# A change to a kernel

A Trainium2 kernel in raw Bass. Each change is traced through the code before it is run; then its result is given, and at the end why.

## The inputs

From the reference program:

~~~python
D_MODEL = 2048
BATCH = 1
SEQ = 256
DEPTH = 1
DEC_BATCH = 8
DEC_SEQ = 16
PAST_LEN = 128
CHUNK = 64
HEAD_DIM = 128
FOX_HEADS = 8
FOX_WIDTH = FOX_HEADS * HEAD_DIM
GDN_HEADS = 8
GDN_DK = 128
GDN_DV = 128
GDN_QK_WIDTH = GDN_HEADS * GDN_DK
GDN_V_WIDTH = GDN_HEADS * GDN_DV
GDN_CONV_CH = 2 * GDN_QK_WIDTH + GDN_V_WIDTH
CONV_W = 4
MIX_WIDTH = FOX_WIDTH + GDN_V_WIDTH
IN_SPLITS = (FOX_WIDTH, FOX_WIDTH, FOX_WIDTH, FOX_HEADS,
             GDN_QK_WIDTH, GDN_QK_WIDTH, GDN_V_WIDTH, GDN_HEADS, GDN_HEADS, GDN_V_WIDTH)
IN_COLS = sum(IN_SPLITS)
QBLK = 128
D_FF = ((8 * D_MODEL + 3 * 256 - 1) // (3 * 256)) * 256
DEEPNORM_ALPHA = (2 * DEPTH) ** 0.25
DEEPNORM_BETA = (8 * DEPTH) ** -0.25
FGATE_BIAS_MEAN = 2.0
DT_MIN = 0.001
DT_MAX = 0.1
LN_EPS = 1e-5
RMS_EPS = 1e-6
L2_EPS = 1e-6
kernel_name = 'hybrid_fox_gdn_streaming_encoder_step'
~~~

The reference program's inputs, by name, type and shape:

~~~text
x_prompt: float32 [1, 256, 2048]
x_sample: float32 [8, 16, 2048]
cache_fox_k: float32 [1, 8, 128, 8, 128]
cache_fox_v: float32 [1, 8, 128, 8, 128]
cache_fox_logf: float32 [1, 8, 128, 8]
state_gdn: float32 [1, 8, 8, 128, 128]
state_gdn_conv: float32 [1, 8, 3, 3072]
ln_in_g: float32 [2048]
ln_in_b: float32 [2048]
w_in: float32 [1, 2048, 7192]
fox_f_bias: float32 [1, 8]
fox_norm_w: float32 [1, 128]
gdn_conv_w: float32 [1, 4, 3072]
gdn_a_log: float32 [1, 8]
gdn_dt_bias: float32 [1, 8]
gdn_norm_w: float32 [1, 128]
w_out: float32 [1, 2048, 2048]
ln_mix_g: float32 [1, 2048]
ln_mix_b: float32 [1, 2048]
ffn_w_gate: float32 [1, 2048, 5632]
ffn_w_up: float32 [1, 2048, 5632]
ffn_w_down: float32 [1, 5632, 2048]
ln_ffn_g: float32 [1, 2048]
ln_ffn_b: float32 [1, 2048]
~~~

## The kernel

This version passes the check below. Parts that the changes do not touch are left out, as marked.

~~~python
from contextlib import ExitStack
import numpy as np
import concourse.bass as bass
from concourse import mybir
F32 = mybir.dt.float32
F32R = mybir.dt.float32r
I32 = mybir.dt.int32
ALU = mybir.AluOpType
ACT = mybir.ActivationFunctionType
AX = mybir.AxisListType.X
P = 128
D = 2048
TT = 3
TOK = TT * P
HEADS = 8
HD = 128
NB = 8
NQ = 16
DFF = 5632
KD = D // P
CW = 512
# ... lines 22 to 27 left out
TAP = 4
# ... lines 29 to 76 left out
LOW = 3
LEVELS = 7
BLOCK = 1 << LOW
GROUPS = P // BLOCK
SQUARE = 32
F_OWN = 14
ROWS = 2 * 3 * 8 + 8 * 8
FIRST_LATER = 5
FIRST_TURN_LATER = 2
WARM_IN = 20
G_OWN = 27
G_READ = 17
G_NSS = 5
STORE_AT = 12
MOVE_AT = (12, 15)
MOVED_AT = (29, 35, 41)
X_WHOLE_AT, X_WHOLE_STEP = 20, 6
EARLY = 4
EARLY_TURN_AT = 8
OUT_STORE_AT = 26
# ... lines 97 to 107 stand in the diff
C_OWN = C_SAME + P
NC = C_OWN + BLOCK
def constants():
    i = np.arange(P)
    row, col = i[:, None], i[None, :]
    same = row // NQ == col // NQ
    c = np.zeros((P, NC), np.float32)
    c[:, C_ID:C_ID + P] = row == col
    c[:, C_ONE:C_ONE + P] = 1
    c[:, C_LP:C_LP + P] = row <= col
    c[:, C_LS:C_LS + P] = (row <= col) & same
    c[:, C_UP:C_UP + P] = row > col
    c[:, C_US:C_US + P] = (row > col) & same
    c[:, C_MP + P:C_MP + 2 * P] = np.where(col <= row, 0, NEG)
    c[:, C_MS + P:C_MS + 2 * P] = np.where((col <= row) & same, 0, NEG)
    for n in range(STEPS):
        s = 1 << LOW + n
        above = (row // (2 * s) == col // (2 * s)) & (row // s % 2 == 0) & (col // s % 2 == 1)
        c[:, C_LV + n * P:C_LV + (n + 1) * P] = above
    c[:, C_SAME:C_SAME + P] = row // BLOCK == col // BLOCK
    c[:, C_OWN:C_OWN + BLOCK] = row % BLOCK == col[:, 0:BLOCK]
# ... lines 129 to 132 left out
        self.program, self.at = program, next(program)
# ... lines 134 to 136 left out
def encoder_layer(nc, x_prompt, x_sample, cache_k, cache_v, cache_logf, state_gdn, state_conv, ln_in_g, ln_in_b,
# ... lines 138 to 143 left out
    def sem(name):
        if name not in sems:
            sems[name] = top.enter_context(nc.semaphore(name))
        return sems[name]
# ... lines 148 to 153 left out
        return sem(next(name for name, steps in GATE_STEPS.items() if step in steps))
    def gate_count(step):
        return next(steps.index(step) + 1 for steps in GATE_STEPS.values() if step in steps)
    def pool_wait(pool, event, value):
        pool.wait_ge(event, value)
        pool.sem_inc(sem("pool_waited"), 1)
    def sb(ctx, name, shape, dt=F32):
        return ctx.enter_context(nc.sbuf_tensor(name, shape, dt))
    with top:
# ... lines 163 to 170 left out
        bank = [top.enter_context(nc.psum_tensor(f"bank{n}", [P, 512], F32)) for n in range(8)]
# ... lines 172 to 190 left out
        def plain_parts(w, row, c0, slot, dmas=1):
# ... lines 192 to 274 left out
        def rsqrt_rough(y, x, tmp, after):
            after(nc.vector.tensor_scalar(y.bitcast(I32), x.bitcast(I32), -0.5, float(0x5F3759DF), ALU.mult, ALU.add))
            after(nc.vector.tensor_tensor(tmp, y, y, ALU.mult))
            after(nc.vector.scalar_tensor_tensor(out=tmp, in0=tmp, scalar=-0.5, in1=x, op0=ALU.mult, op1=ALU.mult))
            after(nc.vector.scalar_tensor_tensor(out=y, in0=tmp, scalar=1.5, in1=y, op0=ALU.add, op1=ALU.mult))
        def rsqrt_refined(y, x, tmp, after):
            c = 0.375 ** 0.5
            after(nc.vector.tensor_tensor(tmp, y, y, ALU.mult))
            after(nc.vector.scalar_tensor_tensor(out=tmp, in0=tmp, scalar=c, in1=x, op0=ALU.mult, op1=ALU.mult))
            after(nc.vector.scalar_tensor_tensor(out=tmp, in0=tmp, scalar=-1.25 / c, in1=tmp, op0=ALU.add,
                                                 op1=ALU.mult))
            after(nc.vector.scalar_tensor_tensor(out=y, in0=tmp, scalar=1.875, in1=y, op0=ALU.add, op1=ALU.mult))
        def rsqrt(y, x, tmp, after):
            rsqrt_rough(y, x, tmp, after)
            rsqrt_refined(y, x, tmp, after)
# ... lines 290 to 313 left out
        def ln_unit_act(q):
            x = ln_quarter(q, 0)
            nc.scalar.activation(x, x, ACT.Identity, scale=rstd[:, 0:1], bias=shift[:, 0:1])\
# ... lines 317 to 338 left out
        def ln_val_act(act, norm, k, xt, gbc):
# ... lines 340 to 342 left out
            nc.scalar.activation(xt[:, k % 2, :], bank[6 + k % 2][:, 0:TOK], ACT.Identity,
                                 scale=gbc[:, 0, k:k + 1], bias=gbc[:, 1, k:k + 1]).then_inc(sem("n_val"), 1)
# ... lines 345 to 352 left out
        def early_unit(eng, t, q):
            x = ln_quarter(q, t)
            if t < TT - 1:
                nc.scalar.activation(x, x, ACT.Identity, scale=rstd[:, t:t + 1], bias=shift[:, t:t + 1])\
# ... lines 357 to 368 left out
        def early_val_act(act, t, xt, gbc):
            act.wait_ge(sem("n_ps"), KD + t + 1)
            for k in range(EARLY):
                nc.scalar.activation(xt[:, t, k * P:(k + 1) * P], EARLY_BANK[t][:, k * P:(k + 1) * P], ACT.Identity,
                                     scale=gbc[:, 0, k:k + 1], bias=gbc[:, 1, k:k + 1]).then_inc(sem("n_val"), 1)
# ... lines 374 to 384 left out
        def act_block(act, g0, i, per, mixer, evac, width=CW):
# ... lines 386 to 394 left out
        def dve_block(dve, g0, i, per, mixer, width=CW):
# ... lines 396 to 402 left out
        with mid:
# ... lines 404 to 425 left out
            gbuf = sb(mid, "gbuf", [P, TT, CW])
            with ExitStack() as ctx:
# ... lines 428 to 449 left out
                def start_pool(pool):
                    pool.dma_start(ident, const_in[:, C_ID:C_ID + P]).then_inc(sem("consts"), 16)
                    nc.gpsimd.memset(gbias[:], 0.0).then_inc(sem("bias_zero"), 1)
                    pool_wait(pool, sem("bias_zero"), 1)
                    pool_wait(pool, sem("x_in2_1"), 16)
# ... lines 455 to 536 left out
            b3, b4, b5, b6, b7 = bank[3:8]
# ... lines 538 to 546 left out
            def pairs():
                return [(a, j, slice(32 * j, 32 * j + 32)) for a in range(2) for j in range(4)]
            def per_token(x, h, n=TT):
                return x[:, 0:n, bass.ds(h, 1)].broadcast_to([P, n, HD])
            with ExitStack() as ctx:
# ... lines 552 to 585 left out
                def gates_pe(pe):
# ... lines 587 to 591 left out
                    def sums(col, pairs):
                        for j, (l, r) in enumerate(pairs):
                            ins = nc.tensor.matmul(sums_ps[:, col:col + r.free_size()], l, r,
                                                   start=(j == 0), stop=(j == len(pairs) - 1))
# ... lines 596 to 607 left out
                def gates_act(act):
# ... lines 609 to 611 left out
                    nc.scalar.activation(mag[:], mag[:], ACT.Exp, scale=-1.0).then_inc(gate_event("emag"), 1)
                    act.wait_ge(gate_event("emag"), gate_count("emag"))
                    nc.scalar.activation(mag[:], mag[:], ACT.Ln, bias=1.0).then_inc(gate_event("lnmag"), 1)
                def beta_act(act):
                    nc.scalar.activation(beta[:], gate[:, :, 16:24], ACT.Tanh, scale=0.5).then_inc(gate_event("tanhb"), 1)
# ... lines 617 to 665 left out
                def fox_pe(pe, h, first=False):
                    later = FIRST_LATER if first else 0
                    def W(name):
                        pe.wait_ge(sem(name), h + 1)
                    yield 2
                    pe.wait_ge(sem("acc_free"), TT * (h + 1))
                    for t in range(TT):
                        last = nc.tensor.transpose(b3[:, t * P:(t + 1) * P], fbuf[:, t, 0:HD], ident)
# ... lines 674 to 678 left out
                    def key_rows():
                        W("f_col")
                        for n, c in enumerate((ncol[:, 0:1].broadcast_to([P, P]), ncol[:, 1:2].broadcast_to([P, P]),
                                               nrep[:], ncol[:, 2:3].broadcast_to([P, P]))):
                            last = nc.tensor.transpose(b7[:, n * P:(n + 1) * P], c, ident)
# ... lines 684 to 694 left out
                    nc.tensor.matmul(b3[:, 0:2 * P], qT[:, P:2 * P], kT[:, 0:2 * P], start=True, stop=True)
                    nc.tensor.matmul(b3[:, 2 * P:3 * P], qT[:, 0:P], kT[:, 0:P], start=True, stop=True)\
# ... lines 697 to 700 left out
                    for a, j, c in pairs():
# ... lines 702 to 710 left out
                    nc.tensor.transpose(b7[:, 0:P], sc[:, 2, 0:P], ident).then_inc(sem("f_pT_ps1"), 1)
# ... lines 712 to 720 left out
                    for a, j, c in pairs():
# ... lines 722 to 726 left out
                    for t in range(TT):
                        last = nc.tensor.transpose(b3[:, t * P:(t + 1) * P], fo[:, t, :], ident)
# ... lines 729 to 731 left out
                def fox_act(act, h, first=False):
                    later = FIRST_LATER if first else 0
                    def W(name):
                        act.wait_ge(sem(name), h + 1)
# ... lines 736 to 740 left out
                    nc.scalar.activation(qT, b3[:, 0:TOK], ACT.Copy, scale=SCALE)
                    act.wait_ge(sem("zeros"), 1)
                    nc.scalar.activation(by_parity(qm[:]), of_parity(b3[:, 2 * P:TOK]), ACT.Copy, scale=SCALE)\
# ... lines 744 to 763 left out
                    nc.scalar.activation(mixF_hi[:, bass.ds(h, 1), :], b3[:, 0:TOK].unsqueeze(1), ACT.Copy, scale=nwf[:])\
                        .then_inc(sem("f_mix_hi"), 1)
                def fox_dve(dve, h, first=False):
                    later = FIRST_LATER if first else 0
                    def W(name):
                        dve.wait_ge(sem(name), h + 1)
                    own = [0]
                    def after(ins):
                        own[0] += 1
                        ins.then_inc(sem("f_own"), 1)
                        dve.wait_ge(sem("f_own"), F_OWN * h + own[0])
# ... lines 775 to 793 left out
                    if first:
# ... lines 795 to 806 left out
                        key_rows = tiles(b7[:, :], 4)
# ... lines 808 to 815 left out
                    nc.vector.scalar_tensor_tensor(
                        out=sc[:, 1, :], in0=b3[:, 0:2 * P], scalar=cfox[:, 1, bass.ds(h, 1)],
                        in1=fb[:, 1:3, :].rearrange("p a c -> p (a c)"), op0=ALU.add, op1=ALU.add)
                    nc.vector.scalar_tensor_tensor(
                        out=sc[:, 0, 0:P], in0=b3[:, 2 * P:3 * P], scalar=cfox[:, 0, bass.ds(h, 1)],
# ... lines 821 to 823 left out
                    after(nc.vector.scalar_tensor_tensor(
# ... lines 825 to 832 left out
                    for n, op in ((0, ALU.mult), (1, ALU.add)):
                        after(nc.vector.tensor_tensor(
# ... lines 835 to 840 left out
                    nc.vector.tensor_copy(by_parity(pm[:]), of_parity(b7[:, 0:P])).then_inc(sem("f_pT1"), 1)
# ... lines 842 to 846 left out
                    after(last)
# ... lines 848 to 851 left out
                    after(last)
                    after(nc.vector.tensor_scalar(fss[:], fss[:], 1.0 / HD, 1e-6, ALU.mult, ALU.add))
                    yield 32 + later
                    rsqrt(frs[:], fss[:], pol[:], after)
# ... lines 856 to 860 left out
                    nc.vector.scalar_tensor_tensor(
                        out=mixF_lo[:, bass.ds(h, 1), :], in0=b3[:, 0:TOK].unsqueeze(1), scalar=nwf[:],
# ... lines 863 to 872 left out
                def gdn_evac(act, h, t):
                    wait_acc(act, "acc", HEADS + h, t, G_GDN + NP_IN * (h + 1))
                    nc.scalar.activation(gbuf[:, t, :], bank[t][:, :], ACT.Copy).then_inc(sem("acc_free"), 1)
# ... lines 876 to 885 left out
                def fox_pool(pool):
# ... lines 887 to 905 left out
                    def store(h, last):
                        pool_wait(pool, sem("acc_free"), TT * (h + 1))
# ... lines 908 to 913 left out
                        if not last:
                            pool_wait(pool, sem("f_kcT1"), h + 1)
                            load_keys(h + 1)
                            pool_wait(pool, sem("f_fb"), h + 1)
                            load_rows(h + 1)
                            pool_wait(pool, sem("f_o_ps"), h + 1)
                            load_cache(vc, cache_v, h + 1, "vc_in")
                    pool_wait(pool, sem("n_ps"), 4)
                    load_keys(0)
                    load_cache(vc, cache_v, 0, "vc_in")
                    pool_wait(pool, gate_event("lf_ready"), gate_count("lf_ready"))
# ... lines 925 to 928 left out
                    pool_wait(pool, sem("f_neg"), 2)
                    pool.dma_start(rows.rearrange("(r p) -> r p", p=P), negT[0:ROWS, :]).then_inc(sem("rows_out"), 16)
                    pool_wait(pool, sem("rows_out"), 16)
# ... lines 932 to 934 left out
                    pool_wait(pool, sem("f_stored"), 64 * HEADS)
                    pool_wait(pool, sem("lf_stored"), 32)
# ... lines 937 to 959 left out
            with ExitStack() as ctx:
# ... lines 961 to 969 left out
                oq = cv[:, 2, :].rearrange("p (t c) -> p t c", t=TT)
                R, vn, nv = (work_a[:, (3 + n) * TOK:(4 + n) * TOK].rearrange("p (t c) -> p t c", t=TT)
                             for n in range(3))
                ke = sb(ctx, "ke", [P, TT, HD])
                dec = sb(ctx, "dec", [P, TT, P])
                decT = sb(ctx, "decT", [P, TT, P])
                go = dec
                UZ = sb(ctx, "UZ", [P, 2, TT, P])
                U, Z = UZ[:, 0], UZ[:, 1]
# ... lines 979 to 981 left out
                qkdT = sb(ctx, "qkdT", [P, TT, P])
                S = work_b[:, 0:NB * HD].rearrange("p (b c) -> p b c", b=NB)
                vm = work_b[:, NB * HD:NB * HD + 2 * HD].rearrange("p (a c) -> p a c", a=2)
                kqm = work_b[:, NB * HD + 2 * HD:NB * HD + 2 * HD + 2 * NB * NQ].rearrange("p (b c) -> p b c", b=NB)
                half_swap = [(lane + NQ) % 32 for lane in range(32)]
                eGm = sb(ctx, "eGm", [P, 2, HEADS])
                eGs = sb(ctx, "eGs", [P, HEADS])
                nbem = sb(ctx, "nbem", [P, 2, HEADS])
                gkp = sb(ctx, "gkp", [P, 2])
# ... lines 991 to 1002 left out
                zg = sb(ctx, "zg", [P, TT, HD])
                cvb = (b4, b5, b3)
# ... lines 1005 to 1007 left out
                def tl(x, t, c=P):
                    return x[:, t * c:(t + 1) * c]
                def last_head(h):
                    return isinstance(h, int)
                def stream_banks(h):
                    if last_head(h):
                        return (b7, 0), (b5, 0), (b7, 2 * P), (b5, 2 * P)
                    return (b7, 0), (b5, 0), (b6, 0), (b4, P)
                def turn_bank(h):
                    return b6 if last_head(h) else b3
                def gdn_pe(pe, h):
                    def W(name):
                        pe.wait_ge(sem(name), h + 1)
                    def L(name, n, per_head):
                        pe.wait_ge(sem(name), per_head * h + n)
                    yield 2
                    pe.wait_ge(sem("acc_free"), TT * (HEADS + h + 1))
                    for p, a in enumerate(GDN_KIND):
                        yield 2 + p
                        if p == 0:
                            W("g_state")
                        if p == 2:
                            W("g_mix")
                        for t in range(TT):
                            last = nc.tensor.transpose(tl(cvb[p], t), gbuf[:, t, a * HD:(a + 1) * HD], ident)
                        last.then_inc(sem("g_raw_ps"), 1)
                    yield KEYS_AT
                    L("g_cv", 1, 3), W("g_mix")
                    for t in range(TT):
                        last = nc.tensor.transpose(tl(b6, t), tl(gkT, t), ident)
                    last.then_inc(sem("g_tok_ps"), 1)
# ... lines 1039 to 1045 stand in the diff
                    last.then_inc(sem("g_tok_ps"), 1)
                    for n in range(LOW, LEVELS):
                        step = n - LOW + 1
                        yield LEVEL_AT[n]
                        L("g_Ua", step, STEPS + 1)
                        if step == 1:
                            W("g_ke")
                        if n == 5:
                            for t in range(TT):
                                last = nc.tensor.matmul(tl(b4, t + 1), tl(gkT, t), tl(gqT, t), start=True, stop=True)
                            last.then_inc(sem("g_qk_ps"), 1)
                        if n == 6:
                            W("g_qkdT")
                        nc.tensor.matmul(tl(b4, 0), A[:, 0, :], U[:, 0, :], start=True, stop=True)\
                            .then_inc(sem("g_Za_ps"), 1)
                        if 1 << n > SQUARE:
                            nc.tensor.transpose(tl(b5, 1), U[:, 0, :], ident).then_inc(sem("g_Ta_ps"), 1)
                        L("g_Ub", step, STEPS + 1)
                        for t in range(1, n_tiles(n)):
                            last = nc.tensor.matmul(tl(b6, t), A[:, t, :], U[:, t, :], start=True, stop=True)
                        last.then_inc(sem("g_Zb_ps"), 1)
                        if 1 << n > SQUARE:
                            nc.tensor.transpose(b7[:, 0:P], U[:, 1, :], ident).then_inc(sem("g_Tb_ps"), 1)
                        yield LEVEL_AT[n] + 1
                        L("g_Za", step, STEPS)
                        if step > 1:
                            L("g_Ta", step - 1, STEPS - 1)
                        else:
                            L("g_ss", 2, 2)
                        nc.tensor.matmul(tl(b5, 0), T[:, 0, :], Z[:, 0, :], start=True, stop=True)\
                            .then_inc(sem("g_UZa_ps"), 1)
                        L("g_Zb", step, STEPS)
                        if step > 1:
                            L("g_Tb", step - 1, STEPS - 1)
                        for t in range(1, n_tiles(n)):
# ... lines 1081 to 1106 stand in the diff
                        .then_inc(sem("g_v0_ps"), 1)
                    yield LEVELS_DONE + 1
# ... lines 1109 to 1147 stand in the diff
                    last.then_inc(sem("g_oT_ps"), 1)
                def gdn_act(act, h):
                    def W(name):
                        act.wait_ge(sem(name), h + 1)
                    def L(name, n, per_head):
                        act.wait_ge(sem(name), per_head * h + n)
                    yield 2
                    for p, a in enumerate(GDN_KIND):
                        yield 2 + p
                        L("g_raw_ps", p + 1, 3)
                        nc.scalar.activation(ext[:, a, :, 3:], cvb[p][:, 0:TOK].rearrange("p (s q) -> p s q", q=NQ),
                                             ACT.Copy).then_inc(sem("g_ext"), 1)
                        nc.scalar.activation(cv[:, a, :], cvb[p][:, 0:TOK], ACT.Copy,
                                             scale=cw[:, bass.ds((TAP - 1) * 24 + a * 8 + h, 1)])\
                            .then_inc(sem("g_tap"), 1)
                    def tanh(p):
                        L("g_sum", p + 1, 3)
                        nc.scalar.activation(cvb[p][:, 0:TOK], cv[:, GDN_KIND[p], :], ACT.Tanh, scale=0.5)\
                            .then_inc(sem("g_th"), 1)
                    def squares(p, bk, scratch):
                        L("g_tok_ps", p + 1, 3)
                        for t in range(TT):
                            last = nc.scalar.activation(scratch[:, t, :], tl(bk, t), ACT.Square,
                                                        accum_out=nss[:, GDN_KIND[p], t:t + 1])
                        last.then_inc(sem("g_ss"), 1)
                    yield 5
                    tanh(0)
                    W("g_decin")
                    nc.scalar.activation(dec[:], dec[:], ACT.Exp).then_inc(sem("g_dec"), 1)
                    yield KEYS_AT
                    squares(0, b6, Z)
                    yield LANES_AT
                    for t in range(TT):
                        last = nc.scalar.activation(ke[:, t, :], tl(b6, t), ACT.Copy, scale=eR[:, t, bass.ds(h, 1)])
                    last.then_inc(sem("g_ke"), 1)
                    yield DECAY_AT
                    for t in range(TT):
                        last = nc.scalar.activation(decT[:, t, :], tl(grow, t), ACT.Relu, bias=Gc[:, t, bass.ds(h, 1)])
                    last.then_inc(sem("g_fall"), 1)
                    W("g_fall")
# ... lines 1188 to 1194 stand in the diff
                    yield VALUE_AT + 6
                    L("g_tok_ps", 3, 3), L("g_nrs", ROOT_STEPS, ROOT_STEPS)
# ... lines 1197 to 1202 stand in the diff
                    W("g_Tb_ps")
                    nc.scalar.activation(T[:, 1, :], b7[:, 0:P], ACT.Copy).then_inc(sem("g_Tb"), 1)
                    def decays(streams):
                        for b in streams:
# ... lines 1207 to 1220 stand in the diff
                    W("g_oT_ps")
                    nc.scalar.activation(mixG_hi[:, bass.ds(h, 1), :], turn_bank(h)[:, 0:TOK].unsqueeze(1), ACT.Copy,
                                         scale=nwg2[:]).then_inc(sem("g_mix_hi"), 1)
                def gdn_dve(dve, h):
                    V = nc.vector
                    def W(name):
                        dve.wait_ge(sem(name), h + 1)
                    def L(name, n, per_head):
                        dve.wait_ge(sem(name), per_head * h + n)
                    own = [0]
                    def after(ins):
                        own[0] += 1
                        ins.then_inc(sem("g_own"), 1)
                        L("g_own", own[0], G_OWN)
                    def col(x, t):
                        return x[:, t, bass.ds(h, 1)]
                    def conv(p, taps):
                        a = GDN_KIND[p]
                        L("g_ext", p + 1, 3), L("g_pre", p + 1, 3), L("g_tap", p + 1, 3)
                        out = cv[:, a, :].rearrange("p (s q) -> p s q", q=NQ)
                        for r in taps:
                            w = cw[:, bass.ds(r * 24 + a * 8 + h, 1)]
                            ins = V.scalar_tensor_tensor(out=out, in0=ext[:, a, :, r:r + NQ], scalar=w, in1=out,
                                                         op0=ALU.mult, op1=ALU.add)
                            if r < TAP - 2:
                                after(ins)
# ... lines 1247 to 1255 left out
                    for t in range(TT):
                        m = C_MP if t < 2 else C_MS
                        ins = V.scalar_tensor_tensor(out=dec[:, t, :], in0=tl(grow, t), scalar=col(Gc, t),
# ... lines 1259 to 1263 left out
                    yield KEYS_AT
                    conv(1, range(2))
                    L("g_ss", 1, 2)
                    after(V.tensor_scalar(nss[:, 1, :], nss[:, 1, :], 4e-6, None, ALU.add))
                    assert own[0] == G_NSS
                    after(V.reciprocal(rec[:], nss[:, 1, :]))
                    after(V.tensor_tensor(gkr[:].unsqueeze(3), gk[:, :, :, bass.ds(h, 1)],
                                          rec[:].unsqueeze(1).broadcast_to([P, 2, TT]).unsqueeze(3), ALU.mult))
                    W("g_dec"), W("g_kk_ps")
                    for t in range(TT):
                        ins = V.scalar_tensor_tensor(out=A[:, t, :], in0=tl(b4, t), scalar=gkr[:, 0, t:t + 1],
                                                     in1=dec[:, t, :], op0=ALU.mult, op1=ALU.mult)
                    after(ins)
                    yield LANES_AT
                    after(V.tensor_tensor(U[:], A, cn[:, C_SAME:C_SAME + P].unsqueeze(1).broadcast_to([P, TT, P]),
                                          ALU.mult))
                    after(V.tensor_reduce(diag.rearrange("p (t c) -> p t c", t=TT),
                                          U[:].rearrange("p t (g c) -> p t c g", g=GROUPS), AX, ALU.add))
                    V.tensor_copy(inv, cn[:, C_OWN:C_OWN + BLOCK].unsqueeze(1).broadcast_to([P, TT, BLOCK]))\
                        .then_inc(sem("g_inv"), 1)
                    for k in range(1, BLOCK):
                        ins = V.stream_shuffle(below[:, k, :], diag,
                                               [lane // BLOCK * BLOCK + k for lane in range(SQUARE)])
                    ins.then_inc(sem("g_low"), 1)
                    yield QUERY_AT
                    conv(1, range(2, TAP - 1))
                    yield QUERY_AT + 1
# ... lines 1291 to 1295 left out
                    after(V.tensor_tensor(T[:].rearrange("p t (g c) -> p t g c", g=GROUPS),
# ... lines 1297 to 1299 left out
                    V.transpose(U[:, 0, :], T[:, 0, :]).then_inc(sem("g_Ua"), 1)
                    V.transpose(U[:, 1:3, :], T[:, 1:3, :]).then_inc(sem("g_Ub"), 1)
                    conv(2, range(2, TAP - 1))
                    for n in range(LOW, LEVELS):
                        step = n - LOW + 1
                        m = n_tiles(n)
                        yield LEVEL_AT[n]
# ... lines 1307 to 1310 left out
                                        lv[n].unsqueeze(1).broadcast_to([P, m - 1, P]), ALU.mult)\
                            .then_inc(sem("g_Zb"), 1)
                        yield LEVEL_AT[n] + 1
                        L("g_UZa_ps", step, STEPS), L("g_Ua", step, STEPS + 1)
                        V.tensor_tensor(U[:, 0, :], U[:, 0, :], tl(b5, 0), ALU.subtract).then_inc(sem("g_Ua"), 1)
                        L("g_UZb_ps", step, STEPS), L("g_Ub", step, STEPS + 1)
                        V.tensor_tensor(U[:, 1:m, :], U[:, 1:m, :], tiles(b7[:, 2 * P:(m + 1) * P], m - 1), ALU.subtract)\
                            .then_inc(sem("g_Ub"), 1)
                        if 2 << n <= SQUARE:
                            L("g_Ua", step + 1, STEPS + 1)
                            V.transpose(T[:, 0, :], U[:, 0, :]).then_inc(sem("g_Ta"), 1)
                            L("g_Ub", step + 1, STEPS + 1)
                            V.transpose(T[:, 1, :], U[:, 1, :]).then_inc(sem("g_Tb"), 1)
                        if n == LOW:
                            silu(2)
                        if n == 4:
                            L("g_ss", 2, 2)
                            V.tensor_scalar(gkp[:].unsqueeze(2), nbem[:, :, bass.ds(h, 1)], rec[:, 2:3], None, ALU.mult)
                            after(V.tensor_scalar(floor[:], nss[:, 0, :], 1e-6 * HD, 4e-12 * HD, ALU.mult, ALU.add))
                        if n == 5:
# ... lines 1331 to 1358 stand in the diff
                        W("g_S2_ps"), W("g_S1")
                        V.scalar_tensor_tensor(out=S1[:], in0=S1[:], scalar=eL[:, 1, bass.ds(h, 1)], in1=b4[:, 0:P],
                                               op0=ALU.mult, op1=ALU.add).then_inc(sem("g_S1_new"), 1)
                    yield LEVELS_DONE + 5
                    W("g_o_ps"), W("g_oq2")
                    V.tensor_copy(go[:, 0, :], tl(b3, 0))
                    after(V.tensor_tensor(go[:, 1:3, :], oq[:, 1:3, :], tiles(b3[:, P:3 * P], 2), ALU.add))
                    assert own[0] == G_READ
                    if last_head(h):
                        prompt_state()
                        yield LEVELS_DONE + 8
                    for t in range(TT):
                        ins = V.scalar_tensor_tensor(out=R[:, t, :], in0=go[:, t, :], scalar=1.0, in1=go[:, t, :],
                                                     op0=ALU.mult, op1=ALU.mult, accum_out=gss[:, t:t + 1])
                    after(ins)
                    after(V.scalar_tensor_tensor(out=gss[:], in0=gss[:], scalar=1.0 / HD, in1=floor[:], op0=ALU.mult,
                                                 op1=ALU.add))
                    rsqrt(grs[:], gss[:], pol[:], after)
                    L("g_zg", 2, 2)
                    for t in range(TT):
                        ins = V.scalar_tensor_tensor(out=go[:, t, :], in0=go[:, t, :], scalar=grs[:, t:t + 1],
                                                     in1=zg[:, t, :], op0=ALU.mult, op1=ALU.mult)
                    ins.then_inc(sem("g_o"), 1)
                    yield LEVELS_DONE + 8
                    if last_head(h):
                        yield LEVELS_DONE + 11
# ... lines 1385 to 1388 left out
                    for j, (bk, c) in enumerate(stream_banks(h)):
                        part = S[:, 2 * j:2 * j + 2, :].rearrange("p w c -> p (w c)")
                        ins = V.tensor_tensor(part, part, bk[:, c:c + 2 * P], ALU.add)
# ... lines 1392 to 1400 left out
                def gdn_pool(pool, h):
                    G = nc.gpsimd
                    def W(name):
                        pool_wait(pool, sem(name), h + 1)
                    for p, a in enumerate(GDN_KIND):
                        pool_wait(pool, sem("g_ext"), 3 * h + p + 1)
                        if p == 0:
                            G.memset(ext[:, :, 0, 0:3], 0.0)
                        G.tensor_copy(ext[:, a, 1:2 * P // NQ, 0:3], ext[:, a, 0:2 * P // NQ - 1, NQ:NQ + 3])
                        G.tensor_copy(ext[:, a, 2 * P // NQ:, 0:3],
                                      cprev[:, bass.ds(a * 8 + h, 1), :].rearrange("p o (b r) -> p (o b) r", r=3))\
                            .then_inc(sem("g_pre"), 1)
                    pool_wait(pool, sem("f_o_ps"), HEADS)
                    of_pair = kqm.rearrange("p (j a) c -> p j (a c)", a=2)
                    pool_wait(pool, sem("g_cv"), 3 * h + 1)
                    for a in range(2):
                        last = G.tensor_copy(of_pair[:, :, 3 * NQ * a:3 * NQ * a + NQ],
                                             tl(gkT, 2).rearrange("p (j c) -> p j c", j=4)[:, :, NQ * a:NQ * a + NQ])
                    last.then_inc(sem("g_kqm"), 1)
                    W("g_low")
                    for k in range(BLOCK - 1, 0, -1):
                        done = ROW_STEPS * h + 2 * (BLOCK - 1 - k) + 1
                        pool.wait_ge(sem("g_inv"), done)
                        G.tensor_tensor(prod[:, :, 0:k], tiles(below[:, k, :])[:, :, 0:k],
                                        inv[:, :, k:k + 1].broadcast_to([P, TT, k]), ALU.mult).then_inc(sem("g_inv"), 1)
                        pool.wait_ge(sem("g_inv"), done + 1)
                        G.tensor_tensor(inv[:, :, 0:k], inv[:, :, 0:k], prod[:, :, 0:k], ALU.subtract)\
                            .then_inc(sem("g_inv"), 1)
                    steps = [0]
                    def root(ins):
                        steps[0] += 1
                        ins.then_inc(sem("g_nrs"), 1)
                        pool_wait(pool, sem("g_nrs"), ROOT_STEPS * h + steps[0])
                    pool_wait(pool, sem("g_own"), G_OWN * h + G_NSS)
                    x, y, square = nss[:, 1, :], nrs[:], npol[:]
                    root(G.tensor_scalar(y.bitcast(I32), x.bitcast(I32), -0.5, float(0x5F3759DF), ALU.mult, ALU.add))
                    for c0, c1, c2 in ((1.5, -0.5, 0.0), (1.875, -1.25, 0.375)):
                        root(G.tensor_tensor(square, y, y, ALU.mult))
                        root(G.tensor_tensor(square, square, x, ALU.mult))
                        if c2:
                            root(G.tensor_scalar(npol2[:], square, c2, c1, ALU.mult, ALU.add))
                            root(G.tensor_tensor(square, square, npol2[:], ALU.mult))
                            root(G.tensor_scalar(square, square, c0, None, ALU.add))
                        else:
                            root(G.tensor_scalar(square, square, c1, c0, ALU.mult, ALU.add))
                        root(G.tensor_tensor(y, y, square, ALU.mult))
                    root(G.tensor_tensor(nrs[:].unsqueeze(2), nrs[:].unsqueeze(2), bhalf[:, :, bass.ds(h, 1)], ALU.mult))
                    pool_wait(pool, sem("g_cv"), 3 * h + 2)
                    G.tensor_copy(of_pair[:, :, NQ:3 * NQ], tl(gqT, 2).rearrange("p (j c) -> p j c", j=4))\
                        .then_inc(sem("g_kqm"), 1)
                    W("g_decT")
                    for to, m in ((slice(0, 2), C_LP), (slice(2, 3), C_LS)):
                        x = decT[:, to, :]
                        last = G.tensor_tensor(x, x, cn[:, m:m + P].unsqueeze(1).broadcast_to(
                            [P, to.stop - to.start, P]), ALU.mult)
                    last.then_inc(sem("g_decTm"), 1)
                    pool_wait(pool, sem("acc_free"), TT * (HEADS + h + 1))
                    pool.dma_start(o_cp[0, 0].rearrange("r (a g c) -> r a g c", a=3, c=HD)[:, :, bass.ds(h, 1), :]
                                   .rearrange("r a o c -> r a (o c)"),
                                   gbuf[P - 3:P, 1, 0:3 * HD].rearrange("p (a c) -> p a c", a=3))\
                        .then_inc(sem("g_rows_out"), 16)
                    for b in range(NB):
                        pool.dma_start(
                            o_cs[0, b].rearrange("r (a g c) -> r a g c", a=3, c=HD)[:, :, bass.ds(h, 1), :]
                            .rearrange("r a o c -> r a (o c)"),
                            gbuf[(b + 1) * NQ - 3:(b + 1) * NQ, 2, 0:3 * HD].rearrange("p (a c) -> p a c", a=3))\
# ... lines 1467 to 1480 stand in the diff
                def store_state(eng, h):
                    eng.wait_ge(sem("g_state"), h + 2)
                    eng.dma_start(o_sp[0, 0, bass.ds(h, 1)].rearrange("o k v -> (o k) v"), S1[:])\
                        .then_inc(sem("g_S_out"), 16)
                    eng.dma_start(o_ss[0, :, bass.ds(h, 1)].rearrange("b o k v -> k b (o v)"), S[:])\
                        .then_inc(sem("g_S_out"), 16)
                def next_state(eng, n, h):
                    if n == STORE_AT:
                        store_state(eng, h)
                    if n == STORE_AT + 2:
                        eng.wait_ge(sem("g_S_out"), 32 * (h + 1))
                        load_state(eng, h + 1)
                def gdn_sp(sp):
                    sp.wait_ge(sem("f_kcT1"), HEADS)
                    load_state(sp, 0)
                    for n in range(RAW + A_DVE, NP_IN):
                        loads(sp, G_GDN + NP_IN + n, n % RAW, gdn_parts(1, n, n % RAW))
                    with sp.Fori(0, HEADS - 2) as i:
                        for n in range(NP_IN):
# ... lines 1500 to 1510 left out
                def gdn_stage_pool(pool):
# ... lines 1512 to 1514 left out
                    pool_wait(pool, sem("f_mix"), HEADS)
# ... lines 1516 to 1519 left out
                def gdn_stage_act(act):
                    act.wait_ge(sem("f_stored"), 64 * HEADS)
                    with act.Fori(0, HEADS - 1) as i:
                        act_block(act, G_GDN + NP_IN, i, NP_IN, Course(gdn_act(act, i)), lambda t: (
                            act.wait_ge(sem("g_zg"), 2 * (i + 1)), act.wait_ge(sem("g_rows_out"), 16 * (NB + 1) * (i + 1)),
# ... lines 1525 to 1533 left out
                OUT_BANKS = (("acc", ACC, 2 * HEADS), ("accb", (b3, b4, b7), 0))
# ... lines 1535 to 1547 left out
                def gdn_stage_dve(dve):
# ... lines 1549 to 1551 left out
                    link(dve, nc.vector.stream_shuffle(eGs[:], eG[:, 2, :], half_swap))
                    for a in range(2):
                        nc.vector.tensor_scalar(eGm[:, a, :], eGs[:], parity[:, 1 - a:2 - a], None, ALU.mult)
# ... lines 1555 to 1622 left out
        with ExitStack() as ctx:
# ... lines 1624 to 1631 left out
            def ln1_pool(pool):
                for q in range(QUARTERS):
                    if q > 0:
                        pool_wait(pool, sem("x_whole"), TT * q)
                    else:
                        pool_wait(pool, sem("n_ps"), KD + TT)
# ... lines 1638 to 1640 left out
                    pool_wait(pool, sem("gbq_in"), 32 * (q + 1))
                    pool_wait(pool, sem("n_ps"), KD + TT + 4 * q)
                    for t in range(TT):
                        x = ln_quarter(q, t)
                        pool_wait(pool, sem("w_used"), G_UP0 + X_WHOLE_AT + X_WHOLE_STEP * (2 * TT * q + t))
                        nc.gpsimd.tensor_tensor(x, x, gbq[:, 0, :], ALU.mult).then_inc(sem("x_times"), 1)
                    for t in range(TT):
                        x = ln_quarter(q, t)
                        pool_wait(pool, sem("x_times"), TT * q + t + 1)
                        pool_wait(pool, sem("w_used"), G_UP0 + X_WHOLE_AT + X_WHOLE_STEP * (2 * TT * q + TT + t))
# ... lines 1651 to 1767 left out
            def up_act(act, g0, j0, i):
                for t in range(TT):
                    wait_acc(act, "acc", gate_block(j0) + i, t, g0 + NP_IN + 2 * NP_IN * i)
                    nc.scalar.activation(sg[:, t, :], bank[t][:, :], ACT.Tanh, scale=0.5)\
# ... lines 1772 to 2058 left out
~~~

## The check

Each version is built for the chip and then run in the instruction-level simulator with its race detector on. The run must end, and the outputs must be finite and agree with the reference within bounds. A version can fail by a data race, a semaphore race, a deadlock, NaN or inf, wrong values, a read of memory that it has not written, or a refusal by the build. The simulator fills memory that was never written with NaN and refuses most reads of bytes that still belong to an earlier tile.

## Change 1, to the kernel above

~~~diff
--- before.py
+++ after.py
@@ -97,11 +97,11 @@
 GDN_KIND = (1, 0, 2)
 ROW_STEPS = 2 * BLOCK - 1
 ROOT_STEPS = 12
-KEYS_AT, LANES_AT, DECAY_AT = 7, 9, 11
-QUERY_AT, VALUE_AT = 14, 21
+KEYS_AT, LANES_AT, DECAY_AT = 8, 9, 11
+QUERY_AT, VALUE_AT = 15, 21
 SPREAD_AT = 18
-LEVEL_AT = {3: 21, 4: 24, 5: 28, 6: 31}
-LEVELS_DONE = 34
+LEVEL_AT = {3: 26, 4: 28, 5: 31, 6: 33}
+LEVELS_DONE = 36
 STEPS = LEVELS - LOW
 C_BM = C_LV + STEPS * P
 C_SAME = C_BM + NB
@@ -1039,7 +1039,7 @@
                     for t in range(TT):
                         last = nc.tensor.matmul(tl(b4, t), tl(gkT, t), tl(gkT, t), start=True, stop=True)
                     last.then_inc(sem("g_kk_ps"), 1)
-                    yield QUERY_AT + 4
+                    yield QUERY_AT + 7
                     L("g_cv", 2, 3)
                     for t in range(TT):
                         last = nc.tensor.transpose(tl(b5, t), tl(gqT, t), ident)
@@ -1081,26 +1081,20 @@
                             last = nc.tensor.matmul(tl(b7, t + 1), T[:, t, :], Z[:, t, :], start=True, stop=True)
                         last.then_inc(sem("g_UZb_ps"), 1)
                         if n == 4:
-                            yield VALUE_AT + 5
+                            yield LEVEL_AT[n] + 2
                             L("g_cv", 3, 3)
                             for t in range(TT):
                                 last = nc.tensor.transpose(tl(b3, t), tl(cv[:, 2, :], t), ident)
                             last.then_inc(sem("g_tok_ps"), 1)
-                        if n == 5:
-                            yield LEVEL_AT[n] + 2
-                            W("g_nv")
-                            pe.wait_ge(sem("g_kqm"), 2 * (h + 1))
-                            pe.wait_ge(sem("g_S_in"), 16 * (h + 1))
-                            for a, j, c in pairs():
-                                last = nc.tensor.matmul(
-                                    b3[c, a * P:(a + 1) * P], kqm[:, 2 * j + a, :], S[:, 2 * j + a, :], start=True,
-                                    stop=True)
-                            last.then_inc(sem("g_ks_ps"), 1)
-                        if n == 6:
-                            yield LEVEL_AT[n] + 2
-                            W("g_R2"), W("g_oq2")
-                            nc.tensor.matmul(tl(b3, 0), U[:, 2, :], R[:, 2, :], start=True, stop=True)\
-                                .then_inc(sem("g_v2_ps"), 1)
+                    yield LEVELS_DONE - 1
+                    W("g_nv")
+                    pe.wait_ge(sem("g_kqm"), 2 * (h + 1))
+                    pe.wait_ge(sem("g_S_in"), 16 * (h + 1))
+                    for a, j, c in pairs():
+                        last = nc.tensor.matmul(
+                            b3[c, a * P:(a + 1) * P], kqm[:, 2 * j + a, :], S[:, 2 * j + a, :], start=True,
+                            stop=True)
+                    last.then_inc(sem("g_ks_ps"), 1)
                     yield LEVELS_DONE
                     L("g_Ua", STEPS + 1, STEPS + 1)
                     nc.tensor.matmul(tl(b6, 0), U[:, 0, :], nv[:, 0, :], start=True, stop=True)\
@@ -1109,39 +1103,39 @@
                     W("g_v0")
                     nc.tensor.matmul(tl(b4, 0), ke[:, 0, :], vn[:, 0, :], start=True, stop=True)\
                         .then_inc(sem("g_S1_ps"), 1)
-                    W("g_v2")
-                    nc.tensor.matmul(tl(b3, 2), qkdT[:, 2, :], vn[:, 2, :], start=True, stop=True)
-                    nc.tensor.matmul(tl(b3, 0), qkdT[:, 0, :], vn[:, 0, :], start=True, stop=True)
-                    yield LEVELS_DONE + 2
+                    yield LEVELS_DONE + 3
                     W("g_S1")
                     nc.tensor.matmul(b5[:, 0:P], tl(gkT, 1), S1[:], start=True, stop=True)
                     nc.tensor.matmul(b5[:, P:2 * P], tl(gqT, 1), S1[:], start=True, stop=True)\
                         .then_inc(sem("g_ks1_ps"), 1)
+                    W("g_R2")
+                    nc.tensor.matmul(b7[:, 0:P], U[:, 2, :], R[:, 2, :], start=True, stop=True)\
+                        .then_inc(sem("g_v2_ps"), 1)
+                    W("g_oq2")
+                    nc.tensor.matmul(tl(b3, 0), qkdT[:, 0, :], vn[:, 0, :], start=True, stop=True)
                     spread = stream_banks(h)
                     def streams(j):
                         rows, (bk, c) = slice(32 * j, 32 * j + 32), spread[j]
                         return nc.tensor.matmul(bk[:, c:c + 2 * P], ke[rows, 2, :],
                                                 vm[rows].rearrange("p a c -> p (a c)"), start=True, stop=True)
-                    yield LEVELS_DONE + 4
+                    yield LEVELS_DONE + 5
                     L("g_Ub", STEPS + 1, STEPS + 1), W("g_R1")
                     nc.tensor.matmul(tl(b6, 0), U[:, 1, :], R[:, 1, :], start=True, stop=True)\
                         .then_inc(sem("g_v1_ps"), 1)
-                    yield LEVELS_DONE + 5
-                    if last_head(h):
-                        W("g_vm")
-                        streams(0), streams(1)
+                    W("g_v2")
+                    nc.tensor.matmul(tl(b3, 2), qkdT[:, 2, :], vn[:, 2, :], start=True, stop=True)
+                    yield LEVELS_DONE + 7
                     W("g_v1")
                     nc.tensor.matmul(tl(b3, 1), qkdT[:, 1, :], vn[:, 1, :], start=True, stop=True)\
                         .then_inc(sem("g_o_ps"), 1)
                     nc.tensor.matmul(b4[:, 0:P], ke[:, 1, :], vn[:, 1, :], start=True, stop=True)\
                         .then_inc(sem("g_S2_ps"), 1)
+                    W("g_vm")
+                    streams(0), streams(1)
                     if last_head(h):
                         W("g_S2_ps")
-                    else:
-                        W("g_vm")
-                        streams(0), streams(1)
                     streams(2), streams(3).then_inc(sem("g_Ss_ps"), 1)
-                    yield LEVELS_DONE + 12
+                    yield LEVELS_DONE + 11
                     W("g_o")
                     for t in range(TT):
                         last = nc.tensor.transpose(tl(turn_bank(h), t), go[:, t, :], ident)
@@ -1188,7 +1182,7 @@
                     nc.scalar.activation(decT[:], decT[:], ACT.Exp, scale=-1.0).then_inc(sem("g_decT"), 1)
                     yield QUERY_AT
                     tanh(1)
-                    yield QUERY_AT + 5
+                    yield QUERY_AT + 3
                     squares(1, b5, qkdT)
                     yield VALUE_AT
                     tanh(2)
@@ -1197,6 +1191,7 @@
                     for t in range(TT):
                         last = nc.scalar.activation(nv[:, t, :], tl(b3, t), ACT.Copy, scale=nrs[:, t:t + 1])
                     last.then_inc(sem("g_nv"), 1)
+                    nc.scalar.activation(zg[:], gbuf[:, :, 3 * HD:], ACT.Tanh, scale=0.5).then_inc(sem("g_thz"), 1)
                     yield LEVEL_AT[6]
                     W("g_Ta_ps")
                     nc.scalar.activation(T[:, 0, :], tl(b5, 1), ACT.Copy).then_inc(sem("g_Ta"), 1)
@@ -1207,14 +1202,11 @@
                             last = nc.scalar.activation(S[:, b, :], S[:, b, :], ACT.Copy,
                                                         scale=eL[:, 2 + b, bass.ds(h, 1)])
                         return last
-                    yield LEVELS_DONE - 2
-                    W("g_ks_ps")
-                    decays(range(2))
-                    nc.scalar.activation(zg[:], gbuf[:, :, 3 * HD:], ACT.Tanh, scale=0.5).then_inc(sem("g_thz"), 1)
                     yield LEVELS_DONE + 1
                     W("g_S1_ps")
                     nc.scalar.activation(S1[:], b4[:, 0:P], ACT.Copy).then_inc(sem("g_S1"), 1)
-                    decays(range(2, 5))
+                    W("g_ks_ps")
+                    decays(range(5))
                     yield LEVELS_DONE + 4
                     decays(range(5, NB)).then_inc(sem("g_Sdec"), 1)
                     yield 48
@@ -1331,28 +1323,26 @@
                             W("g_qk_ps")
                             W("g_decTm")
                             V.tensor_tensor(qkdT[:], tiles(b4[:, P:4 * P]), decT[:], ALU.mult).then_inc(sem("g_qkdT"), 1)
-                        if n == 5:
-                            yield LEVEL_AT[n] + 2
-                            W("g_ks_ps")
-                            V.scalar_tensor_tensor(out=R[:, 2, :], in0=tl(b3, 0), scalar=gkp[:, 0:1],
-                                                   in1=nv[:, 2, :], op0=ALU.mult, op1=ALU.add)
-                            after(V.tensor_scalar(dec[:, 2, :], tl(b3, 0), col(eGm, 0), None, ALU.mult))
-                            after(V.scalar_tensor_tensor(out=dec[:, 2, :], in0=tl(b3, 1), scalar=col(eGm, 1),
-                                                         in1=dec[:, 2, :], op0=ALU.mult, op1=ALU.add))
-                            V.scalar_tensor_tensor(out=R[:, 2, :], in0=tl(b3, 1), scalar=gkp[:, 1:2],
-                                                   in1=R[:, 2, :], op0=ALU.mult, op1=ALU.add).then_inc(sem("g_R2"), 1)
-                            V.stream_shuffle(oq[:, 2, :], dec[:, 2, :], half_swap).then_inc(sem("g_oq2"), 1)
                     yield LEVELS_DONE
-                    W("g_v2_ps")
-                    V.tensor_copy(vn[:, 2, :], tl(b3, 0)).then_inc(sem("g_v2"), 1)
                     W("g_v0_ps")
                     V.tensor_copy(vn[:, 0, :], tl(b6, 0)).then_inc(sem("g_v0"), 1)
+                    W("g_ks_ps")
+                    V.scalar_tensor_tensor(out=R[:, 2, :], in0=tl(b3, 0), scalar=gkp[:, 0:1],
+                                           in1=nv[:, 2, :], op0=ALU.mult, op1=ALU.add)
+                    after(V.tensor_scalar(dec[:, 2, :], tl(b3, 0), col(eGm, 0), None, ALU.mult))
+                    after(V.scalar_tensor_tensor(out=dec[:, 2, :], in0=tl(b3, 1), scalar=col(eGm, 1),
+                                                 in1=dec[:, 2, :], op0=ALU.mult, op1=ALU.add))
+                    V.scalar_tensor_tensor(out=R[:, 2, :], in0=tl(b3, 1), scalar=gkp[:, 1:2],
+                                           in1=R[:, 2, :], op0=ALU.mult, op1=ALU.add).then_inc(sem("g_R2"), 1)
+                    V.stream_shuffle(oq[:, 2, :], dec[:, 2, :], half_swap).then_inc(sem("g_oq2"), 1)
                     yield LEVELS_DONE + 1
                     W("g_ks1_ps")
                     V.scalar_tensor_tensor(out=R[:, 1, :], in0=b5[:, 0:P], scalar=gkr[:, 1, 1:2], in1=nv[:, 1, :],
                                            op0=ALU.mult, op1=ALU.add)
                     V.tensor_scalar(oq[:, 1, :], b5[:, P:2 * P], col(eG, 1), None, ALU.mult).then_inc(sem("g_R1"), 1)
                     yield LEVELS_DONE + 4
+                    W("g_v2_ps")
+                    V.tensor_copy(vn[:, 2, :], b7[:, 0:P]).then_inc(sem("g_v2"), 1)
                     W("g_v1_ps")
                     V.tensor_copy(vn[:, 1, :], tl(b6, 0)).then_inc(sem("g_v1"), 1)
                     def prompt_state():
@@ -1467,14 +1457,14 @@
                             .then_inc(sem("g_rows_out"), 16)
                     if not last_head(h):
                         load_decay_rows(pool, h + 1)
+                    W("g_thz")
+                    G.tensor_scalar(zg[:], zg[:], 1.0, None, ALU.add).then_inc(sem("g_zg"), 1)
+                    pool_wait(pool, sem("g_zg"), 2 * h + 1)
+                    G.tensor_tensor(zg[:], zg[:], gbuf[:, :, 3 * HD:], ALU.mult).then_inc(sem("g_zg"), 1)
                     W("g_v2")
                     G.tensor_tensor(vm, vn[:, 2, :].unsqueeze(1).broadcast_to([P, 2, HD]),
                                     parity[:].unsqueeze(2).broadcast_to([P, 2, HD]), ALU.mult)\
                         .then_inc(sem("g_vm"), 1)
-                    W("g_thz")
-                    G.tensor_scalar(zg[:], zg[:], 1.0, None, ALU.add).then_inc(sem("g_zg"), 1)
-                    pool_wait(pool, sem("g_zg"), 2 * h + 1)
-                    G.tensor_tensor(zg[:], zg[:], gbuf[:, :, 3 * HD:], ALU.mult).then_inc(sem("g_zg"), 1)
                 def load_state(eng, h):
                     eng.dma_start(S[:], state_gdn[0, :, bass.ds(h, 1)].rearrange("b o k v -> k b (o v)"))\
                         .then_inc(sem("g_S_in"), 16)
~~~

### Trace

1. Hunks in order.
- Constants: `KEYS_AT` 8, `QUERY_AT` 15, `LEVEL_AT` {3:26, 4:28, 5:31, 6:33}, `LEVELS_DONE` 36.
- PE: the q transpose into b5 (third-from-last `g_tok_ps` group, second increment) yields at `QUERY_AT + 7`.
- PE: the v transpose yields at `LEVEL_AT[4] + 2`; the `kqm`·`S` matmuls (b3, `g_ks_ps`) move behind the level loop; the v2 matmul leaves level 6.
- PE tail: v2 now writes `b7[:, 0:P]` after `W("g_R2")`; `tl(b3, 0)` follows `W("g_oq2")`; `tl(b3, 2)` follows `W("g_v2")`; `streams(0), streams(1)` follow `g_S2_ps` for every head.
- ACT: `squares(1, b5, qkdT)` at `QUERY_AT + 3`; the `zg` Tanh moves after `g_nv`; `decays(range(5))` after `W("g_ks_ps")`.
- DVE: the R2/oq2 block moves after the v0 copy; the v2 copy reads b7, at `LEVELS_DONE + 4`.
- Pool: the two `zg` operations move ahead of `W("g_v2")`.

2. The yield numbers. `Course`, `act_block` and `dve_block` interleave each head program with the weight stream of the next projection, apparently resuming a program once the stream position reaches the yielded number. PE yields: 2, 2, 3, 4, 8, 22, 26, 27, 28, 29, 30, 31, 32, 33, 34, 35, 36, 37, 39, 41, 43, 47. ACT: 2, 2–4, 5, 8, 9, 11, 15, 18, 21, 27, 33, 37, 40, 48. DVE: 2, 5, 8, 9, 15, 16, (18), 26–29, 31–34, 36, 37, 40, 41, 44 (47 for the last head), 48. All three sequences stay non-decreasing, and the largest remains the unchanged 48.

3. Does an engine now wait at an earlier position than the producer issues? `squares(1)` begins `L("g_tok_ps", p + 1, 3)`, value 3h+2. The second increment comes from the PE q transpose. Before: PE at 14+4 = 18, ACT at 14+5 = 19. After: PE at 15+7 = 22, ACT at 15+3 = 18. The ACT queue is a strict FIFO per the Trainium skill (PSUM — Partial Sum Buffer), so ACT stands at position 18 until PE has passed positions up to 21.

4. The same inversion for `nv`. ACT at `VALUE_AT + 6` = 27 runs `L("g_tok_ps", 3, 3)`. PE issues the v transpose at `LEVEL_AT[4] + 2` = 30; before it was 26 against 27. A cycle arises only if PE's stream items between 18 and 22, or 27 and 30, need ACT work placed in that window. Inversions exist in the passing code (DVE waited `g_ks1_ps` at 35, PE issued it at 36; now 37 against 39), but with a gap of one. Here the gaps are 4 and 3. What ACT does per stream position lies in the left-out bodies of `act_block` and `dve_block`; the printed names (`RAW + A_DVE`, `n % RAW`, `w_used`) show a ring of weight slots but not who fills them when.

5. A cycle within the printed head programs? PE q transpose needs `g_cv` 2 from DVE's silu of q, which needs `g_th` from `tanh(1)` at ACT 15, ahead of `squares(1)`. No cycle. PE level 3 waits `L("g_ss", 2, 2)` after the transpose at 22. The v transpose needs `g_cv` 3 from `silu(2)` in DVE level 3, needing `tanh(2)`, which ACT reaches after `squares(1)`; that unblocks once PE passes 22. DVE at level 4 waits `g_ss` 2, also met. ACT's `g_Ta`/`g_Tb` copies come after `g_nv`, and PE waits them in level 6, after 30. Resolved within the printed programs.

6. Tail waits, h = 0. PE: `g_nv`≥1 → ks → `g_Ua`≥5 → v0 → `g_v0` → S1 → `g_S1` → ks1 → `g_R2` → v2 → `g_oq2` → `g_R1` → v1 → `g_v2` → `g_v1` → `g_vm`. DVE: `g_v0_ps`, `g_ks_ps`, R2, oq2, `g_ks1_ps`, R1, `g_v2_ps`, v2, `g_v1_ps`, v1. Each PE wait on a DVE step is met by one whose own wait PE has already issued; ACT raises `g_nv` and, behind `g_S1_ps`, `g_S1`. Pool reaches `g_vm` after `g_thz` (ACT at 27) and `g_v2`. Pool's `g_zg` counts stay 2h+1, 2h+2.

7. `g_own` count: the two `after` calls of the moved block still precede `assert own[0] == G_READ`; the total stays 17.

8. b3. ks overwrites the v transposes after `W("g_nv")`, ACT's last read. DVE reads b3 columns 0:256 in the R2 block; the last PSUM read increments `g_R2`, followed by the shuffle with `g_oq2`. PE writes `tl(b3, 0)` after both waits, and `tl(b3, 2)`, `tl(b3, 1)` later. `g_o_ps` rides the last of the three, and matmuls complete in program order (the Trainium skill, TensorE: Matmul & The Clock Gate). Closed by `W("g_oq2")`.

9. b7, the new operand. Earlier users: ACT's copy of `b7[:, 0:P]` into `T[:, 1, :]` (PE waited `g_Tb` 3 in level 6), and DVE's `U[:, 1:m, :]` subtract of level 6 reading b7 from column 256. The PE no longer has `L("g_Ub", STEPS + 1, ...)` before the v2 write. That subtract precedes the R2 block in DVE's queue, and the `after` calls wait for completion of later instructions before `g_R2` rises, so `W("g_R2")` covers it. `streams(0)` overwrites b7 0:256 after `W("g_v2")` and `W("g_vm")`. `U[:, 2, :]` was finished at an earlier level, ahead of `g_R2` in the same way.

10. b5 and b6. ks1 writes b5 after `g_S1`, behind `g_v0` and `g_Ua` 5, so DVE's level-6 read of `tl(b5, 0)` is done. `streams(1)` into b5 follows `W("g_R1")`. v1 into `tl(b6, 0)` follows `W("g_v0")`; `streams(2)` into b6 follows `W("g_v1")`. The q transpose into b5 follows `g_cv` 2, which follows `tanh(1)` on `cvb[1]` = b5 and its silu. No unordered pair.

11. SBUF. `oq = cv[:, 2, :]` is written after `g_ks_ps`, which follows the v transpose that reads it. ACT's `decays` rewrite `S` after `W("g_ks_ps")`. The `zg` Tanh for head h+1 follows ACT's `W("g_oT_ps")` of head h, itself behind `g_o`, DVE's last `zg` read. `gbuf` is overwritten only after `act.wait_ge(sem("g_zg"), 2 * (i + 1))`. `dec[:, 2, :]` as scratch follows the `A` products that read it. `gkp` is written at level 4, with an `after` behind it.

12. Weighing. The reordered data paths and banks close on printed waits; the riskiest new access, the v2 write into `b7[:, 0:P]`, is closed by `W("g_R2")`. The one open point is the timing inversion of steps 3 and 4: ACT blocks three to four stream positions before PE issues the transposes it waits for, where the passing code kept PE ahead. If PE's weight stream in those windows depends on ACT's stream work, the result is a hang on every schedule at head 0; those lines are left out. The reversal of both orderings, with gaps far beyond the one seen before, makes a deadlock the forecast, with a pass as the main alternative.

Verdict before the run: it deadlocks (chance of passing: 42 in 100).

### Result

The version failed with a data race.

~~~text
PsumBankConflict: PSUM bank conflict (core 0): PE WRITE(bank7) and the earlier PE WRITE(bank7) both use PSUM bank 7, partitions 0-31, and nothing orders them: the earlier instruction is PE instruction #3380 and engine PE is only synchronized with PE instructions through #3379. PSUM collision: two Tensor Engine matmuls from different row tiles (stationary operands at SBUF partitions 0 and 64, tiling mode 32x128) write the same PSUM bank quadrant (partitions 0-127 and 0-127) without ordering. The PE array runs different row tiles of one tiling mode concurrently; on trn2 this is NRT error 1004 (PSUM_COLLISION) at 4 or more fp32 columns per matmul and silently wrong sums at 1-2 columns.
Prior Instruction I-9097 :  PE Matmult wait:S[g_vm]>=8 out=[dt.float32@bank7_set:[[512, 128], [1, 256]]] in=[dt.float32@work_b_set+1024:[[2048, 32], [1, 256]], dt.float32@ke_set+256:[[384, 32], [1, 128]]] start_tensor_calc=True stop_tensor_calc=True tile_size=(32, 128) tile_position=(0, 0) 
Current Instruction I-9100 :  PE Matmult wait:S[g_S2_ps]>=8 out=[dt.float32@bank7_set+256:[[512, 128], [1, 256]]] in=[dt.float32@work_b_set+132096:[[2048, 32], [1, 256]], dt.float32@ke_set+24832:[[384, 32], [1, 128]]] start_tensor_calc=True stop_tensor_calc=True tile_size=(32, 128) tile_position=(64, 0) 
~~~

## Trying a fix

Both matmuls are the PE's own. The earlier, #3380 after `g_vm` >= 8, is `streams(0)` of the eighth head (row tile 0, bank7 columns 0:256). The current one, after `g_S2_ps` >= 8, is `streams(2)` (row tile 64, bank7 from column 256). `stream_banks` gives the last head b7 twice and b5 twice. Its `W("g_S2_ps")` used to cover the first pair, issued ahead of the incrementing matmul. The change moved `W("g_vm")` and `streams(0), streams(1)` behind that matmul, so the wait covers only through #3379. `streams(1)` and `streams(3)` have the same slip in b5. A completion ordered after the first pair must precede the second. Placing the pair between the `g_o_ps` and `g_S2_ps` matmuls restores that without a new semaphore and keeps one order for every head.

~~~diff
--- before.py
+++ after.py
@@ -1129,8 +1129,8 @@
                     nc.tensor.matmul(tl(b3, 1), qkdT[:, 1, :], vn[:, 1, :], start=True, stop=True)\
                         .then_inc(sem("g_o_ps"), 1)
+                    W("g_vm")
+                    streams(0), streams(1)
                     nc.tensor.matmul(b4[:, 0:P], ke[:, 1, :], vn[:, 1, :], start=True, stop=True)\
                         .then_inc(sem("g_S2_ps"), 1)
-                    W("g_vm")
-                    streams(0), streams(1)
                     if last_head(h):
                         W("g_S2_ps")
~~~

Matmuls complete in order, so `g_S2_ps` >= 8 now covers `streams(0)` and `streams(1)` before b7 and b5 are written again. Counts are unchanged. `g_vm` needs `g_thz` and `g_v2`, neither of which needs `g_S2_ps`, so no printed cycle arises. Seven heads had already run before the message. The remaining risk is the tail after the last head, where the output projection takes b3, b4 and b7 under left-out waits. Chance of passing: 80 in 100.

The patched version passed the check.

The run confirms that the race in bank 7 is gone and that `g_vm` ahead of `g_S2_ps` closes no cycle. It does not show the b5 pair failing by itself, and the patched version was not run on a chip. This cures the fault with real ordering. It orders more than the fault needs: in the first seven heads the `ke[:, 1, :]` matmul into b4 now also waits for Pool's `g_vm`, which only the last head needs. No other printed place needs mending.

## Why change 1 failed

The rule comes from the Trainium skill (PSUM — Partial Sum Buffer): different row tiles may not access one bank at once, and software must order them.

Before the change the last head's guard, `if last_head(h): W("g_S2_ps")`, stood behind a matmul issued after `streams(0), streams(1)`, so it covered both.

A chip would likely report the collision too (not run): the PSUM page gives error 1004 at four or more fp32 columns per matmul.

The trace in hindsight. Step 1 recorded that "`streams(0), streams(1)` follow `g_S2_ps` for every head", but no step asked what the remaining `if last_head(h): W("g_S2_ps")` protected. Step 6 ran h = 0 only.

Step 10 said "`streams(2)` into b6 follows `W("g_v1")`" and ended "No unordered pair". It used the bank map of the other heads. Step 9 checked `streams(0)` against earlier users of b7, but not against `streams(2)`.

Steps 3, 4 and 12 built a deadlock on yield gaps (18 against 22, 27 against 30), resting on unprinted code. The patched version keeps both gaps and ran to the end in the simulator. Step 12's "The reordered data paths and banks close on printed waits" is false for banks 7 and 5 of the last head, so the timing inversion was not "the one open point".

Step 1 calls the q transpose the "third-from-last" `g_tok_ps` group; it is the second of three. Step 9 says that the PE "no longer has" the `g_Ub` wait for `STEPS + 1` before the v2 write. It had none there before the change either: v2 stood in level 6, and that wait came at `LEVELS_DONE + 4`. What is new is that v2 writes b7.

To carry over. When matmuls move past the matmul that increments a semaphore TensorE itself waits on, check which earlier matmuls that wait was covering. Do so on every branch that selects banks, such as a last-head case, looking for different row tiles that write the same quadrant of one PSUM bank.
